# A change to a kernel

A Trainium2 kernel in raw Bass. Each change is traced through the code before it is run; then its result is given, and at the end why.

## The inputs

From the reference program:

~~~python
D_MODEL = 1024
BATCH = 1
SEQ = 256
DEPTH = 2
HEAD_DIM = 64
D_FF = 2816
MACARON_WEIGHT = 0.5
NORM_EPS = 1e-6
QBLK = 128
GATHER_QBLK = 16
NEG_INF = -1e30
FORCE_SCORE = 1e9
REL_BUCKETS = 32
REL_MAX_DIST = 1024
A_SLOT = 0
C_SLOT = 8
D_SLOT = 16
REL_SLOTS = 24
A_HEADS = 8
A_KV_HEADS = 2
A_WINDOW = 128
B_HEADS = 8
MLA_Q_RANK = 256
MLA_KV_RANK = 128
MLA_NOPE = 64
MLA_ROPE = 32
MLA_V = 64
ROPE_THETA = 10000.0
C_HEADS = 8
C_KV_HEADS = 2
CMP_BLOCK = 32
CMP_STRIDE = 16
CMP_HIDDEN = 256
SEL_BLOCK = 64
SEL_TOPK = 8
NSA_WINDOW = 256
D_HEADS = 8
MOBA_BLOCK = 256
MOBA_TOPK = 3
AB_COLS = (A_HEADS * HEAD_DIM, A_KV_HEADS * HEAD_DIM, A_KV_HEADS * HEAD_DIM, MLA_Q_RANK, MLA_KV_RANK, MLA_ROPE)
CD_COLS = (C_HEADS * HEAD_DIM,) + (C_KV_HEADS * HEAD_DIM,) * 6 + (3 * C_HEADS,) + (D_HEADS * HEAD_DIM,) * 3
AB_OUT = A_HEADS * HEAD_DIM + B_HEADS * MLA_V
CD_OUT = C_HEADS * HEAD_DIM + D_HEADS * HEAD_DIM
kernel_name = 'hybrid_swa_mla_nsa_moba_macaron'
def setup_inputs(seed: int = 0) -> dict:
    key = jax.random.key(seed)
    keys = iter(jax.random.split(key, 64))
    def normal(shape, scale):
        return scale * jax.random.normal(next(keys), shape, jnp.float32)
    def dense(fan_in, fan_out):
        return normal((fan_in, fan_out), fan_in ** -0.5)
    def gain(n):
        return 1.0 + normal((n,), 0.05)
    def add_ffn(d, prefix):
        d[prefix + '_pre'] = gain(D_MODEL)
        d[prefix + '_post'] = gain(D_MODEL)
        d[prefix + '_wg'] = dense(D_MODEL, D_FF)
        d[prefix + '_wu'] = dense(D_MODEL, D_FF)
        d[prefix + '_wd'] = dense(D_FF, D_MODEL)
    d = {}
    d['x'] = normal((BATCH, SEQ, D_MODEL), 1.0)
    d['rel_bias_table'] = normal((REL_BUCKETS, REL_SLOTS), 0.3)
    add_ffn(d, 'l0_ffn1')
    d['l0_mix_pre'] = gain(D_MODEL)
    d['l0_mix_post'] = gain(D_MODEL)
    d['l0_w_in'] = dense(D_MODEL, sum(AB_COLS))
    d['l0_sinks'] = normal((A_HEADS,), 0.5)
    d['l0_mla_q_norm'] = gain(MLA_Q_RANK)
    d['l0_mla_w_uq'] = dense(MLA_Q_RANK, B_HEADS * (MLA_NOPE + MLA_ROPE))
    d['l0_mla_kv_norm'] = gain(MLA_KV_RANK)
    d['l0_mla_w_ukv'] = dense(MLA_KV_RANK, B_HEADS * (MLA_NOPE + MLA_V))
    d['l0_w_out'] = dense(AB_OUT, D_MODEL)
    add_ffn(d, 'l0_ffn2')
    add_ffn(d, 'l1_ffn1')
    d['l1_mix_pre'] = gain(D_MODEL)
    d['l1_mix_post'] = gain(D_MODEL)
    d['l1_w_in'] = dense(D_MODEL, sum(CD_COLS))
    d['l1_nsa_pe_k'] = normal((CMP_BLOCK, HEAD_DIM), 0.3)
    d['l1_nsa_pe_v'] = normal((CMP_BLOCK, HEAD_DIM), 0.3)
    d['l1_nsa_wk1'] = dense(CMP_BLOCK * HEAD_DIM, CMP_HIDDEN)
    d['l1_nsa_wk2'] = dense(CMP_HIDDEN, HEAD_DIM)
    d['l1_nsa_wv1'] = dense(CMP_BLOCK * HEAD_DIM, CMP_HIDDEN)
    d['l1_nsa_wv2'] = dense(CMP_HIDDEN, HEAD_DIM)
    d['l1_w_out'] = dense(CD_OUT, D_MODEL)
    add_ffn(d, 'l1_ffn2')
    return d
def setup_inputs(seed=0):
    import zlib
    import numpy as np
    out = dict(_drawn_inputs(seed))
    spreads = {}
    factors = {'l0_sinks': 7.022,
     'l0_ffn2_post': 3.419,
     'l1_ffn1_post': 3.712,
     'l1_nsa_pe_k': 5.097,
     'l1_ffn2_pre': 2.966,
     'l1_ffn2_post': 4.397,
     'l1_mix_post': 3.24}
    for name, (base, spread) in spreads.items():
        noise = np.random.default_rng([zlib.crc32(name.encode()), seed]).standard_normal(out[name].shape)
        drawn = base * np.exp(spread * noise) if base else spread * noise
        out[name] = jnp.asarray(drawn.astype(out[name].dtype))
    for name, factor in factors.items():
        out[name] = (out[name] * factor).astype(out[name].dtype)
    return out
~~~

## The kernel

This version passes the check below. Parts that the changes do not touch are left out, as marked.

~~~python
import math
from contextlib import ExitStack
import numpy as np
import concourse.bass as bass
from concourse import mybir
F32 = mybir.dt.float32
F32R = mybir.dt.float32r
ALU = mybir.AluOpType
ACT = mybir.ActivationFunctionType
AX = mybir.AxisListType.X
P = 128
SEQ = 256
TILES = SEQ // P
# ... lines 14 to 18 left out
HEAD = 64
# ... lines 20 to 23 left out
CMP_BLOCK, CMP_STRIDE, CMP_HID = 32, 16, 256
NCMP = (SEQ - CMP_BLOCK) // CMP_STRIDE + 1
# ... lines 26 to 29 left out
FC = FB // P
# ... lines 31 to 47 left out
def trunk(nc, a, out):
# ... lines 49 to 91 left out
    with ExitStack() as ctx:
# ... lines 93 to 96 left out
        ps = ctx.enter_context(nc.psum_tensor("ps", [P, 8, 512], F32))
# ... lines 98 to 108 left out
        xt_lo = sb("xt_lo", [P, KD, SEQ], F32R)
        gpost = sb("gpost", [P, D])
        h = sb("h", [P, TILES, FB])
        with nc.sbuf_tensor("moba_k", [P, 4, SEQ], F32) as moba_k:
            pass
        ht_hi = sb("ht_hi", [P, FC, SEQ], F32R)
        ht_lo = sb("ht_lo", [P, FC, SEQ], F32R)
        bias = sb("bias", [P, 2 * HEADS, SEQ])
        with nc.sbuf_tensor("end_hi", [P, DOWN], F32R) as end_hi, nc.sbuf_tensor("end_lo", [P, DOWN], F32R) as end_lo, \
                nc.sbuf_tensor("end_ht", [P, 2, FC, SEQ], F32R) as end_ht:
            pass
        heads = sb("heads", [P, 2 * DOWN])
        logit = sb("logit", [P, 3, SEQ])
        probt = sb("probt", [P, 3, SEQ])
        ident = sb("ident", [P, P])
        causal = sb("causal", [P, SEQ])
        cmp_off = sb("cmp_off", [P, TILES, CPAD])
        cmp_ok = sb("cmp_ok", [P, TILES, CPAD])
        grows = sb("grows", [G_ROWS, P])
        gcol = sb("gcol", [P, G_ROWS])
        table = sb("table", [BUCKETS, SLOTS])
        neg_table = sb("neg_table", [SLOTS, BUCKETS])
        half = sb("half", [P, 1])
        spare = sb("spare", [P, 1])
        sumsq = sb("sumsq", [P, n_ss])
        meansq = sb("meansq", [P, n_rstd])
        rstd = sb("rstd", [P, n_rstd])
        low = sb("low", [P, len(ATT) * UNITS])
        total = sb("total", [P, len(ATT) * UNITS])
        share = sb("share", [P, len(ATT) * UNITS])
        cmp_low = sb("cmp_low", [P, TILES, HEADS])
        cmp_sum = sb("cmp_sum", [P, TILES, HEADS])
        neg_sinks = sb("neg_sinks", [P, HEADS])
        sinks = sb("sinks", [P, HEADS])
        sink_exp = sb("sink_exp", [P, UNITS])
        gate = sb("gate", [P, TILES, 3 * HEADS])
        rope_cs = sb("rope_cs", [P, TILES, ROPE])
        w2k = sb("w2k", [P, 2, 2, HEAD])
        w2v = sb("w2v", [P, 2, HEAD])
        hid = sb("hid", [P, 2, 2 * NCMP])
        ROW = SEQ + P
        rows_dram = nc.dram_tensor("bias_rows", [SLOTS, ROW], F32, kind="Internal").ap()
        qk = heads[:, 0:10 * SEQ].rearrange("p (s c) -> p s c", s=10)
        val = heads[:, 10 * SEQ:14 * SEQ].rearrange("p (t c) -> p t c", t=TILES)
        val2 = heads[:, 14 * SEQ:16 * SEQ].rearrange("p (t a c) -> p t a c", t=TILES, a=2)
        end_ht_hi, end_ht_lo = end_ht[:, 0, :, :], end_ht[:, 1, :, :]
        grows0 = probt[0:8, 0, 0:P]
        stage = xn
        bias_rows = logit[0:SLOTS, :, :].rearrange("p t c -> p (t c)")[:, 0:ROW]
        attn = raw_down[:, :].rearrange("p (t c) -> p t c", t=TILES)
        latent = val2[:, :, :, :].rearrange("p t a c -> p t (a c)")[:, :, 0:MLA_KV + ROPE]
        mla_qt = bias[:, HEADS:2 * HEADS, :]
        mla_kt = qk
        lat_hi = down_hi[:, 0:3 * SEQ].rearrange("p (k t) -> p k t", k=3)
# ... lines 163 to 168 stand in the diff
        zv = probt[:, :, :].rearrange("p a b -> p (a b)")[:, 0:480].rearrange("p (m g c) -> p m g c", m=16, g=2)
        vcmp = h[:, :, :].rearrange("p g (a d) -> p g a d", a=4)
        branch = h[:, :, :].rearrange("p t c -> p (t c)").rearrange("p (h d) -> p h d", h=HEADS)
        def bias_of_slot(slot, keys):
            first = bias[:, slot, keys - 1:keys]
            return bass.AP(tensor=first.tensor, offset=first.offset, ap=[list(first.ap[0]), [-1, keys]])
        def score_bank(u):
            return ps[:, u % 3, :]
        def turned_bank(u):
            return ps[:, 3 + u % 3, :]
        def prob_slot(u):
            return logit[:, u % 6, :] if u % 6 < 3 else gpost[:, (u % 6 - 3) * SEQ:(u % 6 - 2) * SEQ]
        def probt_slot(u):
            return probt[:, u % 4, :] if u % 4 < 3 else gpost[:, 3 * SEQ:4 * SEQ]
        x_landed = [[sem(f"x_landed{t}_{part}") for part in range(2)] for t in range(TILES)]
        first_landed = [[sem(f"first_landed{n}_{i}") for i in range(m)] for n, m in enumerate(FIRST_PIECES)]
        first_hi, first_lo = sem("first_hi"), sem("first_lo")
        small_landed, gains_landed = sem("small_landed"), sem("gains_landed")
        main_landed = [sem("main_landed0"), sem("main_landed1")]
        down_landed = sem("down_landed")
        gpost_landed = sem("gpost_landed")
        rows_stored, first_bias_landed, bias_landed = sem("rows_stored"), sem("first_bias_landed"), sem("bias_landed")
        main_hi, main_lo = sem("main_hi"), sem("main_lo")
        d_hi, d_lo = sem("d_hi"), sem("d_lo")
        end_ready, end_h, end_l = sem("end_ready"), sem("end_h"), sem("end_l")
        const_step, table_loaded = sem("const_step"), sem("table_loaded")
        ss_ready, ms_ready, rstd_ready = sem("ss_ready"), sem("ms_ready"), sem("rstd_ready")
        y_ready = sem("y_ready")
        y_scaled, x_new = sem("y_scaled"), sem("x_new")
        xt_ready, xt_h, xt_done = sem("xt_ready"), sem("xt_h"), sem("xt_done")
        prep_ready, prep_done = sem("prep_ready"), sem("prep_done")
        t_ready, t_hi, t_done = sem("t_ready"), sem("t_hi"), sem("t_done")
        gu_ready, silu_done, h_ready = sem("gu_ready"), sem("silu_done"), sem("h_ready")
        ht_ready, ht_h, ht_l = sem("ht_ready"), sem("ht_h"), sem("ht_l")
        down_used = sem("down_used")
        rows_step = sem("rows_step")
        proj_ready, proj_out = sem("proj_ready"), sem("proj_out")
        rope_step = sem("rope_step")
        scores_ready, logits_ready, probs_ready = sem("scores_ready"), sem("logits_ready"), sem("probs_ready")
        pt_ready, pt_copied = sem("pt_ready"), sem("pt_copied")
        pv_ready, head_out, share_step = sem("pv_ready"), sem("head_out"), sem("share_step")
        sink_added, sink_done = sem("sink_added"), sem("sink_done")
        z_hi, z_lo = sem("z_hi"), sem("z_lo")
        hid_ready, hid_done, hid_turned = sem("hid_ready"), sem("hid_done"), sem("hid_turned")
        hid_summed, hid_low = sem("hid_summed"), sem("hid_low")
        hid_spread, hid_zero = sem("hid_spread"), sem("hid_zero")
        cmp_kv_ready, cmp_kv_done, vcmp_zero = sem("cmp_kv_ready"), sem("cmp_kv_done"), sem("vcmp_zero")
        cmp_s_ready, cmp_step, cmp_e, cmp_p_ready = sem("cmp_s_ready"), sem("cmp_step"), sem("cmp_e"), sem("cmp_p_ready")
        neg_sinks_ready, q_zeroed = sem("neg_sinks_ready"), sem("q_zeroed")
        cmp_t_ready, cmp_t_done, cmp_o_ready = sem("cmp_t_ready"), sem("cmp_t_done"), sem("cmp_o_ready")
        gate_exp, gate_done = sem("gate_exp"), sem("gate_done")
        stored = sem("stored")
        block = ctx.enter_context(nc.Block())
        scale_a = -HEAD ** -0.5
# ... lines 223 to 264 left out
        def z_part(i, low):
            wide = down_hi[:, 1024 * i:1024 * (i + 1)].rearrange("p (m c) -> p m c", c=64)
            return wide[:, :, 32 * low:32 * low + 2 * NCMP].rearrange("p m (g c) -> p m g c", g=2)
        def cmp_view(t):
            return hid_rows[:, t, :, :, 0:CPAD].rearrange("p g a c -> p (g a) c")
# ... lines 270 to 285 left out
        def load_x(queue, t):
            for part in range(2):
                cols = slice(part * 512, part * 512 + 512)
# ... lines 289 to 293 left out
        def _(sp):
            def ffn_main(w, j, n):
                cols = bass.ds(j * FB, FB) if not isinstance(j, int) else slice(j * FB, (j + 1) * FB)
# ... lines 297 to 304 left out
            def ffn_down(w, j):
                rows = a[f"{w}_wd"].rearrange("(j c p) n -> j p c n", p=P, c=FC)
                src = rows[j] if isinstance(j, int) else rows[bass.ds(j, 1)].rearrange("o p c n -> (o p) c n")
# ... lines 308 to 380 left out
            for t in range(TILES):
                for part in range(2):
                    sp.wait_ge(x_new, 4 * (len(STAGES) - 1) + 2 * t + part + 1)
                    cols = slice(part * 512, part * 512 + 512)
# ... lines 385 to 387 left out
        def _(pool):
# ... lines 389 to 431 left out
            def rope():
                parts = [slice(i * (ROPE // 2), (i + 1) * (ROPE // 2)) for i in range(2)]
# ... lines 434 to 490 left out
        def _(act):
# ... lines 492 to 620 left out
            def project_out(j0, s_no, copies, tiles=range(TILES)):
                for t in tiles:
                    r = rstd_base[f"pre{s_no}"] + t
                    act.wait_ge(rstd_ready, r + 1)
                    act.wait_ge(proj_ready, j0 + t + 1)
                    for dst, src in copies(t):
                        act.activation(dst, src, ACT.Copy, scale=rstd[:, r:r + 1]).then_inc(proj_out, 1)
            def exps(*names):
                base = UNITS * ATT[names[0]]
                for u in range(base, base + UNITS * len(names)):
# ... lines 631 to 636 left out
                    if u < UNITS and n % HEADS == HEADS - 1:
                        act.wait_ge(sink_added, t + 1)
                        cols = slice(HEADS * t, HEADS * (t + 1))
# ... lines 640 to 643 left out
            j0 = proj_base["w_in0"]
            split_main(n0 + 1, which=(1,))
            project_out(j0, 1, lambda t: [(stage[:, t, 0:256], ps[:, 4 + t, 0:256]),
# ... lines 647 to 649 left out
            for r, (src, width) in enumerate([(stage[:, 0, 0:256], MLA_Q), (stage[:, 1, 0:256], MLA_Q),
# ... lines 651 to 656 left out
            project_out(j0 + 2, 1, lambda t: [(stage[:, t, 640:768], ps[:, 2 + t, 0:P]),
                                              (stage[:, t, 768:1024], ps[:, 2 + t, P:3 * P])])
# ... lines 659 to 664 left out
            project_out(j0 + 4, 1, lambda t: [(stage[:, t, 256:640], ps[:, t, 0:384])])
            lat, j0 = rstd_base["lat"], proj_base["up"]
            act.wait_ge(rstd_ready, lat + 4)
            act.wait_ge(t_ready, job_base["qa"] + 2)
            for t in range(TILES):
                act.wait_ge(proj_ready, j0 + t + 1)
                for b in range(2):
                    act.activation(mla_q[:, t, 4 * b:4 * b + 4, :],
                                   ps[:, 2 + 2 * t + b, 0:384].rearrange("p (h c) -> p h c", h=4), ACT.Copy,
                                   scale=rstd[:, lat + t:lat + t + 1]).then_inc(proj_out, 1)
            exps("swa")
            split_main(n0 + 4)
            for t in range(TILES):
                act.wait_ge(proj_ready, j0 + 2 + t + 1)
                scale = rstd[:, lat + 2 + t:lat + 3 + t]
                for b in range(2):
                    kv = ps[:, 2 * t + b, :].rearrange("p (h c) -> p h c", h=4)
                    act.activation(mla_k[:, t, 4 * b:4 * b + 4, 0:NOPE], kv[:, :, 0:NOPE], ACT.Copy, scale=scale)\
                       .then_inc(proj_out, 1)
                    act.activation(val[:, t, 256 * b:256 * b + 256].rearrange("p (h c) -> p h c", h=4),
                                   kv[:, :, NOPE:2 * NOPE], ACT.Copy, scale=scale).then_inc(proj_out, 1)
            exps("mla")
            split_main(n0 + 5)
            act.wait_ge(pv_ready, 2 * UNITS)
            load_gpost("l0_mix")
            load_bias(act, HEADS, 2 * HEADS, bias_landed)
            for t in range(TILES):
                turned_hi("out0", t)
            join(1, lambda: split_main(n0 + 6))
            ffn(1, 2)
            ffn(2, 3)
            n0 = first_block["l1_mix"]
            j0 = proj_base["w_in1"]
            split_main(n0 + 1, which=(1,))
            project_out(j0, 4, lambda t: [(stage[:, t, 512:896], ps[:, 4 + t, 0:384]),
                                          (val2[:, t, 0, :], ps[:, 4 + t, 384:512])])
            split_main(n0 + 2)
            project_out(j0 + 2, 4, lambda t: [(stage[:, t, 0:512], ps[:, 2 + t, :])], tiles=(0,))
            for i, z in enumerate((zk, zv)):
                act.wait_ge(t_done, job_base[("kvk", "kvv")[i]] + 1)
                act.activation(z_part(i, 0), z, ACT.Copy).then_inc(z_hi, 1)
            project_out(j0 + 2, 4, lambda t: [(stage[:, t, 0:512], ps[:, 2 + t, :])], tiles=(1,))
            split_main(n0 + 3)
            split_main(n0 + 4)
            project_out(j0 + 4, 4, lambda t: [(stage[:, t, 896:1024], ps[:, 4 + t, 0:P]),
                                              (val2[:, t, 1, :], ps[:, 4 + t, P:2 * P]),
                                              (gate[:, t, :], ps[:, 4 + t, 2 * P:2 * P + 24])])
            def silu_hidden(i):
                act.wait_ge(hid_summed, i + 1)
                act.activation(logit[0:2 * NCMP, i, :], logit[0:2 * NCMP, i, :], ACT.Silu).then_inc(hid_done, 1)
            silu_hidden(0)
            split_main(n0 + 5)
            act.wait_ge(t_ready, job_base["qc"] + 2)
            project_out(j0 + 6, 4, lambda t: [(stage[:, t, 0:512], ps[:, 2 + t, :])], tiles=(0,))
            split_main(n0 + 6)
            project_out(j0 + 6, 4, lambda t: [(stage[:, t, 0:512], ps[:, 2 + t, :])], tiles=(1,))
# ... lines 721 to 733 stand in the diff
                job = job_base["kd"] + i
                act.wait_ge(t_ready, job + 1)
                act.wait_ge(t_done, job)
                act.activation(moba_k[:, 2 * i:2 * i + 2, :], t_bank_two(job), ACT.Copy).then_inc(t_done, 1)
            project_out(j0 + 10, 4, lambda t: [(val[:, t, :], ps[:, 2 + t, :])], tiles=(1,))
            split_main(n0 + 9)
            exps("slc", "win", "moba")
            act.wait_ge(pv_ready, UNITS * len(ATT))
            load_gpost("l1_mix")
            for t in range(TILES):
                turned_hi("out1", t)
            join(4, lambda: split_main(n0 + 10))
            ffn(3, 5)
        @block.tensor
        def _(pe):
            def mm(dst, lhs, rhs, start, stop):
                return pe.matmul(dst, lhs, rhs, start=start, stop=stop, skip_group_check=True)
            def three(dst, lhs_hi, lhs_lo, rhs_hi, rhs_lo, start, stop):
                mm(dst, lhs_hi, rhs_hi, start, False)
                mm(dst, lhs_hi, rhs_lo, False, False)
                return mm(dst, lhs_lo, rhs_hi, False, stop)
            def turn(job, parts):
                in_bank = [j for j in range(job) if t_banks[j] == t_banks[job]]
                if in_bank:
                    pe.wait_ge(t_done, in_bank[-1] + 1)
                for dst, src in parts:
                    ins = pe.transpose(dst, src, ident[0:src.shape[0], 0:src.shape[0]])
                ins.then_inc(t_ready, 1)
            def turn_pairs(name, source, count):
                for k in range(count):
                    bank = t_bank(job_base[name] + k)
                    turn(job_base[name] + k, [(bank[:, t * P:(t + 1) * P], source(t, k)) for t in range(TILES)])
            def turn_two(job, source, rows=P):
                turn(job, [(t_bank_two(job)[0:rows, i, t * P:(t + 1) * P], source(t, i))
                           for i in range(2) for t in range(TILES)])
            def turn_four(name, at):
                for i in range(2):
                    turn_two(job_base[name] + i, lambda t, k: stage[:, t, at + (2 * i + k) * P:at + (2 * i + k + 1) * P])
            def turn_whole(src, t, name, before=lambda k: None):
                for group in XT_GROUPS:
                    before(group[-1])
                    for k in group:
                        ins = pe.transpose(xt_bank(name, t, k), src[:, t, k * P:(k + 1) * P], ident[:, :])
                    ins.then_inc(xt_ready, 1)
            def turn_x(s_no, t):
                def x_is_new(k):
                    if s_no == 0:
                        pe.wait_ge(x_landed[t][k // (KD // 2)], 16)
                    else:
                        pe.wait_ge(x_new, 4 * (s_no - 1) + 2 * t + k // (KD // 2) + 1)
                turn_whole(x, t, f"norm{s_no}", x_is_new)
            def product(n, t, width, bank, lo=None, chunks=None, midway={}):
                for k in range(KD):
# ... lines 787 to 800 left out
            def ffn(u, s_no, aside=None):
# ... lines 802 to 805 left out
                def gate_up(jc, g, between=None, tiles=range(TILES)):
                    n = n0 + jc
                    first = isinstance(jc, int) and jc == 0
                    for t in tiles:
# ... lines 810 to 824 left out
                def rows_product(jc, t, part, operands):
                    hi, lo, w_down_hi, w_down_lo = operands
                    for c in range(FC):
                        cols = slice(c * D + part * 512, c * D + part * 512 + 512)
# ... lines 829 to 833 left out
                def down(jc, g, tiles=range(TILES)):
                    pe.wait_ge(ht_l, g(d0 + jc + 1, 1))
                    for part in range(2):
                        pe.wait_ge(d_lo, g(2 * (d0 + jc) + part + 1, 2))
                        for t in tiles:
                            ins = rows_product(jc, t, part, usual)
                    if TILES - 1 in tiles:
# ... lines 841 to 862 left out
                gate_up(FBLOCKS - 1, fixed, tiles=(0,))
                down(FBLOCKS - 2, fixed, tiles=(0,))
                turn_end(0)
                gate_up(FBLOCKS - 1, fixed, tiles=(1,))
# ... lines 867 to 869 left out
                down(FBLOCKS - 2, fixed, tiles=(1,))
# ... lines 871 to 882 left out
            def attention(*parts):
                base = UNITS * ATT[parts[0][0]]
                count = UNITS * len(parts)
                def scores(u):
# ... lines 887 to 890 left out
                    mm(score_bank(u)[:, 0:P * (t + 1)], q_of(hh)[:, t * P:(t + 1) * P], k_of(hh)[:, 0:P * (t + 1)],
# ... lines 892 to 903 left out
                def values(u):
# ... lines 905 to 911 left out
                    for kt in range(t + 1):
                        ins = mm(ps[:, 6 + t, hh * HEAD:(hh + 1) * HEAD], probt_slot(u)[:, kt * P:(kt + 1) * P],
# ... lines 914 to 949 left out
            def turn_k_and_latents():
                pe.wait_ge(proj_out, OUT["w_in0"][1])
                turn_pairs("ka", lambda t, k: stage[:, t, 768:768 + P], 1)
                turn_pairs("lat", lambda t, k: stage[:, t, k * P:(k + 1) * P] if k < 2 else latent[:, t, 0:P], 3)
# ... lines 954 to 959 left out
            for t in range(TILES):
                for b in range(2):
                    for k in range(2):
                        cols = slice(k * 768 + b * 384, k * 768 + b * 384 + 384)
# ... lines 964 to 969 left out
            attention(("swa", lambda hh: qk[:, hh, :], lambda hh: qk[:, 8, :],
                       lambda kt, hh: stage[:, kt, 896 + HEAD * (hh // 4):896 + HEAD * (hh // 4) + HEAD]))
            pe.wait_ge(pt_copied, UNITS)
            pe.wait_ge(logits_ready, UNITS)
            for t in range(TILES):
                for b in range(2):
                    cols = slice(1536 + b * 512, 1536 + b * 512 + 512)
# ... lines 977 to 979 left out
            for i, src in enumerate((mla_q, mla_k)):
# ... lines 981 to 983 left out
                for hh in range(0, HEADS, 2):
                    if i == 0 and hh == 0:
                        pe.wait_ge(head_out, OUT_BEFORE["mla"])
                    turn_two(job_base["mla"] + (HEADS * i + hh) // 2, lambda t, k: src[:, t, hh + k, :], rows=MLA_K)
            pe.wait_ge(t_done, job_base["mla"] + 8)
            attention(("mla", lambda hh: mla_qt[0:MLA_K, hh, :], lambda hh: mla_kt[0:MLA_K, hh, :],
                       lambda kt, hh: val[:, kt, hh * HEAD:(hh + 1) * HEAD]))
            pe.wait_ge(head_out, OUT_BEFORE["slc0"])
            w_out("out0", n0 + 4, 1)
            ffn(1, 2)
            ffn(2, 3)
            n0 = first_block["l1_mix"]
            j0 = proj_base["w_in1"]
            project(n0, j0 + 0, 512, 4, s_no=4)
            def turn_compressed_inputs():
                pe.wait_ge(proj_out, OUT["w_in1"][0])
                turn_pairs("kvk", lambda t, k: stage[:, t, 512:512 + P], 1)
                turn_pairs("ks", lambda t, k: stage[:, t, 768:768 + P], 1)
                turn_pairs("kvv", lambda t, k: stage[:, t, 512 + P:512 + 2 * P], 1)
            project(n0 + 1, j0 + 2, 512, 2, between=turn_compressed_inputs)
            def hidden(i, n, bank):
                pe.wait_ge(z_lo, i + 1)
                for m in range(16):
                    if m % 8 == 0:
                        pe.wait_ge(main_lo, 2 * n + 1 + m // 8)
                    both = down_hi[:, 1024 * i + 64 * m:1024 * i + 64 * (m + 1)]
                    cols = slice(m * CMP_HID, (m + 1) * CMP_HID)
                    mm(ps[0:64, bank, 0:CMP_HID], both, w_hi[:, n % 2, cols], m == 0, False)
                    ins = mm(ps[0:64, bank, 0:CMP_HID], both, w_lo[:, n % 2, cols], False, m == 15)
                ins.then_inc(hid_ready, 1)
            hidden(0, n0 + 2, 0)
            def turn_q():
                pe.wait_ge(proj_out, OUT["w_in1"][1])
                turn_four("qc", 0)
            project(n0 + 3, j0 + 4, 280, 4, between=turn_q)
            def turn_hidden(i, bank):
                pe.wait_ge(hid_done, i + 1)
                for c in range(2):
                    ins = pe.transpose(ps[:, bank, c * 2 * NCMP:(c + 1) * 2 * NCMP],
                                       logit[0:2 * NCMP, i, c * P:(c + 1) * P], ident[0:2 * NCMP, 0:2 * NCMP])
                ins.then_inc(hid_turned, 1)
            def turn_window_keys_and_hidden():
                pe.wait_ge(proj_out, OUT["w_in1"][2])
                turn_pairs("kw", lambda t, k: stage[:, t, 896:1024], 1)
                turn_hidden(0, 1)
            project(n0 + 4, j0 + 6, 512, 2, between=turn_window_keys_and_hidden)
            pe.wait_ge(hid_spread, 1)
            for c in range(2):
                ins = mm(ps[:, 0, 0:2 * NCMP], w2k[:, c, :, :].rearrange("p a d -> p (a d)"), hid[:, c, :], c == 0, c == 1)
            ins.then_inc(cmp_kv_ready, 1)
            pe.wait_ge(t_done, job_base["kw"] + 1)
            hidden(1, n0 + 5, 6)
            def compressed_scores_and_hidden():
                pe.wait_ge(cmp_kv_done, 2)
                for t in range(TILES):
                    for hh in range(HEADS):
                        ins = mm(ps[:, t, hh * CPAD:(hh + 1) * CPAD], qk[:, hh, t * P:(t + 1) * P], kcmp, True, True)
                    ins.then_inc(cmp_s_ready, 1)
                turn_hidden(1, 7)
            project(n0 + 6, j0 + 8, 512, 4, between=compressed_scores_and_hidden)
# ... lines 1044 to 1050 stand in the diff
                for t in range(TILES):
                    pe.wait_ge(cmp_p_ready, t + 1)
                    for g in range(2):
                        ins = pe.transpose(ps[:, t, g * P:(g + 1) * P],
                                           hid_rows[:, t, g, :, :].rearrange("p a c -> p (a c)"), ident[:, :])
                    ins.then_inc(cmp_t_ready, 1)
                pe.wait_ge(cmp_kv_done, 6)
                turn_four("qd", 0)
            def turn_last_keys():
                pe.wait_ge(proj_out, OUT["w_in1"][4])
                turn_four("kd", 512)
            def compressed_values():
                for t in range(TILES):
                    pe.wait_ge(cmp_t_done, t + 1)
                    for g in range(2):
                        ins = mm(ps[:, 4 + t, g * 256:(g + 1) * 256], probt[:, t, g * P:(g + 1) * P],
                                 vcmp[:, g, :, :].rearrange("p a d -> p (a d)"), True, True)
                    ins.then_inc(cmp_o_ready, 1)
            pe.wait_ge(proj_out, OUT["w_in1"][3])
            project(n0 + 7, j0 + 10, 512, 2, between=turn_compressed_probs_and_q,
                    beside={3: turn_last_keys, 6: compressed_values})
            pe.wait_ge(proj_out, OUT["w_in1"][5])
            attention(("slc", lambda hh: qk[:, hh, :], lambda hh: qk[:, 8, :],
                       lambda kt, hh: val2[:, kt, 0, HEAD * (hh // 4):HEAD * (hh // 4) + HEAD]),
                      ("win", lambda hh: qk[:, hh, :], lambda hh: qk[:, 9, :],
                       lambda kt, hh: val2[:, kt, 1, HEAD * (hh // 4):HEAD * (hh // 4) + HEAD]),
                      ("moba", lambda hh: moba_q[:, 4 * (hh % 2) + hh // 2, :], lambda hh: moba_k[:, hh // 2, :],
                       lambda kt, hh: val[:, kt, hh * HEAD:(hh + 1) * HEAD]))
            pe.wait_ge(head_out, OUT_BEFORE["end"])
            w_out("out1", n0 + 8, 4)
            ffn(3, 5)
        @block.vector
        def _(dve):
            outs = [0]
            shares = [0]
            def split_main(n, hi=None, which=(0, 1)):
                for i in which:
                    part = pieces(n)[i]
                    dve.wait_ge(main_hi, (2 * n + 1 if hi is None else hi) + i)
                    dve.tensor_tensor(part(w_lo), part(raw), part(w_hi).bitcast(F32), ALU.subtract).then_inc(main_lo, 1)
            def turned_lo(name, t, gain=None, chunks=range(KD)):
                for k in chunks:
                    group = next(group for group in XT_GROUPS if k in group)
                    if k == group[0]:
                        dve.wait_ge(xt_h, 16 * TURNS[name] + 8 * t + group[-1] + 1)
                    hi = xt_hi[:, k, t * P:(t + 1) * P].bitcast(F32)
                    lo = xt_lo[:, k, t * P:(t + 1) * P]
                    if gain is None:
                        ins = dve.tensor_tensor(lo, xt_bank(name, t, k), hi, ALU.subtract)
                    else:
                        ins = dve.scalar_tensor_tensor(lo, xt_bank(name, t, k), gcol[:, gain + k:gain + k + 1], hi,
                                                       ALU.mult, ALU.subtract)
                    ins.then_inc(xt_done, 1)
            def turned_plain(name, count, dst, scale=1.0):
# ... lines 1105 to 1108 left out
            def turned_q(name, half_of, slots_of):
                for i in range(2):
                    job = job_base[name] + i
                    dve.wait_ge(t_ready, job + 1)
                    for par in range(2):
                        rows = slice(64 * half_of(i, par), 64 * half_of(i, par) + 64)
                        ins = dve.tensor_scalar(slots_of(i, par)[rows, :, :], t_bank_two(job)[64 * par:64 * par + 64, :, :],
# ... lines 1116 to 1122 left out
            def y_scale(s_no, t):
# ... lines 1124 to 1127 left out
                for part in range(2):
                    cols = slice(part * 512, part * 512 + 512)
# ... lines 1130 to 1132 left out
            def x_update(s_no, t):
                r = rstd_base[f"post{s_no}"]
                dve.wait_ge(rstd_ready, r + t + 1)
                for part in range(2):
                    cols = slice(part * 512, part * 512 + 512)
# ... lines 1138 to 1155 left out
            def ffn(u, s_no, aside=None):
# ... lines 1157 to 1162 left out
                def turn_h(jc, g):
# ... lines 1164 to 1167 left out
                    rows = h[:, :, :].rearrange("p t (c r) -> p t c r", c=FC)
                    for q in range(4):
                        for b in range(4):
                            ins = dve.transpose(turned[32 * b:32 * b + 32, :, :, 32 * q:32 * q + 32],
                                                rows[32 * q:32 * q + 32, :, :, 32 * b:32 * b + 32])
# ... lines 1173 to 1177 left out
                def turned_end(t):
                    dve.wait_ge(*((end_h, u + 1), (ht_h, d0 + FBLOCKS))[t])
                    cols = slice(t * P, (t + 1) * P)
# ... lines 1181 to 1222 left out
            def attention(*parts):
                base = UNITS * ATT[parts[0][0]]
                count = UNITS * len(parts)
                def logits(u):
# ... lines 1227 to 1236 left out
                    if name == "swa" and hh == HEADS - 1:
                        dve.wait_ge(logits_ready, u + 1)
                        cols = slice(u + 1 - HEADS, u + 1)
# ... lines 1240 to 1258 left out
            def finish_plain(name, col, extra=None, gate_no=None, add=False):
                def finish(t):
                    cols = slice(UNITS * ATT[name] + HEADS * t, UNITS * ATT[name] + HEADS * (t + 1))
# ... lines 1262 to 1271 left out
                    weights = spread(share[:, cols], [P, HEADS, HEAD])
# ... lines 1273 to 1319 left out
            turned_by_group("qa")
            dve.wait_ge(neg_sinks_ready, 1)
            dve.wait_ge(first_bias_landed, 16)
            dve.wait_ge(d_lo, 2 * FBLOCKS)
            attention(("swa", lambda hh, keys: bias_of_slot(hh, keys), finish_plain("swa", 0, extra=True)))
            for i, (dst, scale) in enumerate(((mla_qt, -MLA_K ** -0.5), (mla_kt, 1.0))):
                if i == 0:
                    split_main(n0 + 4, which=(0,))
                for hh in range(0, HEADS, 2):
                    job = job_base["mla"] + (HEADS * i + hh) // 2
                    dve.wait_ge(t_ready, job + 1)
                    dve.tensor_scalar(dst[0:MLA_K, hh:hh + 2, :], t_bank_two(job)[0:MLA_K, :, :], scale, None, ALU.mult)\
                       .then_inc(t_done, 1)
            attention(("mla", lambda hh, keys: causal[:, SEQ - keys:SEQ], finish_plain("mla", 512)))
            turned_lo("out0", 0)
            split_main(n0 + 4, which=(1,))
            turned_lo("out0", 1)
            split_main(n0 + 5)
            join(1, lambda: split_main(n0 + 6))
            ffn(1, 2)
            ffn(2, 3)
            n0 = first_block["l1_mix"]
            split_main(n0 + 1, which=(1,))
            split_main(n0 + 2)
            def add_places(i, z):
                job = job_base[("kvk", "kvv")[i]]
                dve.wait_ge(t_ready, job + 1)
                pe_cols = gcol[:, (G_PEK, G_PEV)[i]:(G_PEK, G_PEV)[i] + 16]
                for par in range(2):
                    for g in range(2):
                        rows = slice(64 * par, 64 * par + 64)
                        src = t_bank(job)[64 * g:64 * g + 64, :]
                        src = bass.AP(tensor=src.tensor, offset=src.offset + par,
                                      ap=[list(src.ap[0]), [2, 16], [CMP_STRIDE, NCMP]])
                        ins = dve.tensor_tensor(z[rows, :, g, :], src, spread(pe_cols[rows, :], [64, 16, NCMP]), ALU.add)
                ins.then_inc(t_done, 1)
            def z_low(i, z):
                dve.wait_ge(z_hi, i + 1)
                dve.tensor_tensor(z_part(i, 1), z, z_part(i, 0).bitcast(F32), ALU.subtract).then_inc(z_lo, 1)
            add_places(0, zk)
            turned_plain("ks", 1, lambda k: qk[:, 8, :])
            z_low(0, zk)
            add_places(1, zv)
            z_low(1, zv)
            split_main(n0 + 3)
            def sum_hidden(i, bank):
                dve.wait_ge(hid_ready, i + 1)
                dve.tensor_copy(logit[0:2 * NCMP, 2, :], ps[32:32 + 2 * NCMP, bank, 0:CMP_HID]).then_inc(hid_low, 1)
                dve.wait_ge(hid_low, i + 1)
                dve.tensor_tensor(logit[0:2 * NCMP, i, :], ps[0:2 * NCMP, bank, 0:CMP_HID], logit[0:2 * NCMP, 2, :],
                                  ALU.add).then_inc(hid_summed, 1)
            sum_hidden(0, 0)
            split_main(n0 + 4)
# ... lines 1373 to 1378 stand in the diff
            split_main(n0 + 5)
            dve.wait_ge(cmp_kv_ready, 1)
            dve.wait_ge(hid_zero, 1)
            for g in range(2):
                rows = slice(64 * g, 64 * g + 64)
                dve.tensor_copy(kcmp[rows, 0:NCMP], ps[rows, 0, g * NCMP:(g + 1) * NCMP]).then_inc(cmp_kv_done, 1)
            split_main(n0 + 6)
# ... lines 1386 to 1402 stand in the diff
                off = cmp_off[:, t, :].unsqueeze(1).to_broadcast([P, HEADS, CPAD])
                dve.tensor_tensor(cmp_view(t), ps[:, t, 0:HEADS * CPAD].rearrange("p (q c) -> p q c", c=CPAD), off,
                                  ALU.add).then_inc(cmp_step, 1)
                dve.wait_ge(cmp_step, 3 * t + 1)
                dve.tensor_reduce(cmp_low[:, t, :], cmp_view(t), AX, ALU.min).then_inc(cmp_step, 1)
                dve.wait_ge(cmp_step, 3 * t + 2)
                dve.tensor_tensor(cmp_view(t), cmp_view(t), spread(cmp_low[:, t, :], [P, HEADS, CPAD]), ALU.subtract)\
                   .then_inc(cmp_step, 1)
            dve.wait_ge(gate_exp, 2)
            dve.tensor_scalar(gate[:, :, :], gate[:, :, :], 1.0, None, ALU.add).then_inc(gate_done, 1)
            dve.wait_ge(gate_done, 1)
            dve.reciprocal(gate[:, :, :], gate[:, :, :]).then_inc(gate_done, 1)
            dve.wait_ge(gate_done, 2)
            for t in range(TILES):
                dve.wait_ge(cmp_e, t + 1)
                link(dve.tensor_reduce(cmp_sum[:, t, :], cmp_view(t), AX, ALU.add))
                ok = cmp_ok[:, t, :].unsqueeze(1).to_broadcast([P, HEADS, CPAD])
# ... lines 1420 to 1425 stand in the diff
                dve.tensor_copy(probt[:, t, :], ps[:, t, 0:SEQ]).then_inc(cmp_t_done, 1)
            dve.wait_ge(q_zeroed, 6)
            turned_q("qd", lambda i, par: par, lambda i, par: moba_q[:, 4 * par + 2 * i:4 * par + 2 * i + 2, :])
            dve.wait_ge(d_lo, 6 * FBLOCKS)
            for t in range(TILES):
                dve.wait_ge(cmp_o_ready, t + 1)
                outs[0] += 1
                dve.tensor_tensor(attn[:, t, 0:512].rearrange("p (h d) -> p h d", h=HEADS),
                                  ps[:, 4 + t, :].rearrange("p (h d) -> p h d", h=HEADS),
                                  spread(cmp_sum[:, t, :], [P, HEADS, HEAD]), ALU.mult).then_inc(head_out, 1)
            dve.wait_ge(head_out, outs[0])
            dve.wait_ge(bias_landed, 16)
            attention(("slc", lambda hh, keys: bias_of_slot(hh, keys), finish_plain("slc", 0, gate_no=1, add=True)),
                      ("win", lambda hh, keys: bias_of_slot(hh, keys), finish_plain("win", 0, gate_no=2, add=True)),
                      ("moba", lambda hh, keys: bias_of_slot(HEADS + hh, keys), finish_plain("moba", 512)))
            for t in range(TILES):
                turned_lo("out1", t)
            split_main(n0 + 9)
            join(4, lambda: split_main(n0 + 10))
            ffn(3, 5)
def rope_tables():
    inv = (np.float32(10000.0) ** (-np.arange(0, ROPE, 2, dtype=np.float32) / np.float32(ROPE))).astype(np.float32)
    angle = np.arange(SEQ, dtype=np.float32)[:, None] * inv[None, :]
    return np.concatenate([np.cos(angle), np.sin(angle)], axis=1).astype(np.float32)
_INS = ["x", "rel_bias_table"]
for _s in STAGES:
    _INS += [f"{_s}_pre", f"{_s}_post"]
    if _s in FFNS:
        _INS += [f"{_s}_wg", f"{_s}_wu", f"{_s}_wd"]
_INS += ["l0_w_in", "l0_sinks", "l0_mla_q_norm", "l0_mla_w_uq", "l0_mla_kv_norm", "l0_mla_w_ukv", "l0_w_out",
         "l1_w_in", "l1_nsa_pe_k", "l1_nsa_pe_v", "l1_nsa_wk1", "l1_nsa_wk2", "l1_nsa_wv1", "l1_nsa_wv2", "l1_w_out"]
def kernel(**inputs):
    import concourse.bacc as bacc
    from concourse.bass_utils import run_bass_kernel_spmd
    nc = bacc.Bacc("TRN2", target_bir_lowering=False, num_devices=1)
    arrays, args = {}, {}
    given = {name: np.ascontiguousarray(inputs[name]) for name in _INS}
    given["rope_tables"] = rope_tables()
    for name, value in given.items():
        arrays[f"in_{name}"] = value
        args[name] = nc.dram_tensor(f"in_{name}", value.shape, mybir.dt.from_np(value.dtype), kind="ExternalInput").ap()
    out = nc.dram_tensor("out_0", (1, SEQ, D), F32, kind="ExternalOutput").ap()
    trunk(nc, args, out)
    result = run_bass_kernel_spmd(nc, [arrays], core_ids=[0])
    return result.results[0]["out_0"]
~~~

## The check

Each version is built for the chip and then run in the instruction-level simulator with its race detector on. The run must end, and the outputs must be finite and agree with the reference within bounds. A version can fail by a data race, a semaphore race, a deadlock, NaN or inf, wrong values, a read of memory that it has not written, or a refusal by the build. The simulator fills memory that was never written with NaN and refuses most reads of bytes that still belong to an earlier tile.

## Change 1, to the kernel above

~~~diff
--- before.py
+++ after.py
@@ -163,6 +163,7 @@
         lat_lo = down_lo[:, 0:3 * SEQ].rearrange("p (k t) -> p k t", k=3)
         hid_rows = gpost[:, 0:512].rearrange("p (a b j c) -> p a b j c", a=2, b=2, j=4)
         kcmp = gpost[:, 512:512 + CPAD]
+        hid_cols = probt[:, 0:2, :].rearrange("p a b -> p (a b)").rearrange("p (a b j c) -> p a b j c", a=2, b=2, j=4)
         mla_q = xn[:, :, 0:HEADS * MLA_K].rearrange("p t (h c) -> p t h c", h=HEADS)
         mla_k = bias[:, 0:6, :].rearrange("p a b -> p (a b)").rearrange("p (t h c) -> p t h c", t=TILES, h=HEADS)
         zk = logit[:, :, :].rearrange("p a b -> p (a b)")[:, 0:480].rearrange("p (m g c) -> p m g c", m=16, g=2)
@@ -721,13 +722,14 @@
             split_main(n0 + 7)
             silu_hidden(1)
             act.wait_ge(t_ready, job_base["kw"] + 1)
-            project_out(j0 + 8, 4, lambda t: [(stage[:, t, 512:1024], ps[:, 4 + t, :])])
+            project_out(j0 + 8, 4, lambda t: [(stage[:, t, 512:1024], ps[:, 4 + t, :])], tiles=(0,))
             for t in range(TILES):
                 act.wait_ge(proj_out, OUT["w_in1"][2])
                 act.activation(gate[:, t, :], gate[:, t, :], ACT.Exp, scale=-1.0).then_inc(gate_exp, 1)
             for t in range(TILES):
                 act.wait_ge(cmp_step, 3 * t + 3)
                 act.activation(cmp_view(t), cmp_view(t), ACT.Exp, scale=-1.0).then_inc(cmp_e, 1)
+            project_out(j0 + 8, 4, lambda t: [(stage[:, t, 512:1024], ps[:, 4 + t, :])], tiles=(1,))
             split_main(n0 + 8)
             project_out(j0 + 10, 4, lambda t: [(val[:, t, :], ps[:, 2 + t, :])], tiles=(0,))
             for i in range(2):
@@ -1044,7 +1046,7 @@
             pe.wait_ge(hid_spread, 5)
             for g in range(2):
                 for c in range(2):
-                    ins = mm(ps[:, 6, g * HEAD:(g + 1) * HEAD], hid_rows[:, c, g, :, :].rearrange("p a c -> p (a c)"),
+                    ins = mm(ps[:, 6, g * HEAD:(g + 1) * HEAD], hid_cols[:, c, g, :, :].rearrange("p a c -> p (a c)"),
                              w2v[:, c, :], c == 0, c == 1)
             ins.then_inc(cmp_kv_ready, 1)
             def turn_compressed_probs_and_q():
@@ -1373,6 +1375,7 @@
             dve.wait_ge(q_zeroed, 4)
             turned_by_group("qc")
             dve.memset(vcmp, 0.0).then_inc(vcmp_zero, 1)
+            dve.memset(hid_cols[:, :, :, :, :], 0.0).then_inc(vcmp_zero, 1)
             turned_plain("kw", 1, lambda k: qk[:, 9, :])
             dve.wait_ge(hid_turned, 1)
             dve.tensor_copy(hid[:, :, :], ps[:, 1, 0:4 * NCMP].rearrange("p (c r) -> p c r", c=2)).then_inc(hid_spread, 1)
@@ -1386,17 +1389,12 @@
             sum_hidden(1, 6)
             split_main(n0 + 7)
             dve.wait_ge(hid_turned, 2)
+            dve.wait_ge(vcmp_zero, 2)
             for c in range(2):
                 for g in range(2):
                     at = (2 * c + g) * NCMP
-                    dve.tensor_copy(hid_rows[:, c, g, :, 0:NCMP],
+                    dve.tensor_copy(hid_cols[:, c, g, :, 0:NCMP],
                                     ps[:, 7, at:at + NCMP].unsqueeze(1).to_broadcast([P, 4, NCMP])).then_inc(hid_spread, 1)
-            dve.wait_ge(cmp_kv_ready, 2)
-            dve.wait_ge(vcmp_zero, 1)
-            for j in range(4):
-                rows = slice(32 * j, 32 * j + 32)
-                dve.tensor_copy(vcmp[rows, :, j, :], ps[rows, 6, 0:2 * HEAD].rearrange("p (g d) -> p g d", g=2))\
-                   .then_inc(cmp_kv_done, 1)
             dve.wait_ge(const_step, N_CONST)
             for t in range(TILES):
                 dve.wait_ge(cmp_s_ready, t + 1)
@@ -1420,6 +1418,11 @@
                 dve.tensor_tensor(cmp_view(t), cmp_view(t), ok, ALU.mult).then_inc(cmp_p_ready, 1)
                 link(dve.reciprocal(cmp_sum[:, t, :], cmp_sum[:, t, :]))
                 link(dve.tensor_tensor(cmp_sum[:, t, :], cmp_sum[:, t, :], gate[:, t, 0:HEADS], ALU.mult))
+            dve.wait_ge(cmp_kv_ready, 2)
+            for j in range(4):
+                rows = slice(32 * j, 32 * j + 32)
+                dve.tensor_copy(vcmp[rows, :, j, :], ps[rows, 6, 0:2 * HEAD].rearrange("p (g d) -> p g d", g=2))\
+                   .then_inc(cmp_kv_done, 1)
             split_main(n0 + 8)
             for t in range(TILES):
                 dve.wait_ge(cmp_t_ready, t + 1)
~~~

### Trace

1. The diff, in order.
 - New name `hid_cols`: `probt[:, 0:2, :]` seen as [P, 2, 2, 4, 32], 512 F32 columns, no new storage.
 - ACT: `project_out(j0 + 8, ...)` is cut. Tile 0 (bank 4) stays; tile 1 (bank 5, `stage[:, 1, 512:1024]`) goes after the gate and `cmp_view` exponentials.
 - PE: the four value products into bank 6 read `hid_cols`.
 - DVE: a memset of `hid_cols`, second increment of `vcmp_zero`.
 - DVE: a wait for `vcmp_zero` 2; hidden copies go to `hid_cols`; the `cmp_kv_ready` 2 wait and four `vcmp` copies leave.
 - DVE: those come back after the `cmp_p_ready` loop, before `split_main(n0 + 8)`.

2. Does the memset destroy live `zv`, which holds columns 0 to 479 of `probt`? ACT reads `zv` and raises `z_hi` to 2. DVE's `z_low(1, zv)` waits for that value, then reads `zv`. The memset follows many DVE instructions later. `turned_by_group("qc")`, ahead of the memset, waits for `t_ready` from transposes that PE issues only after waiting for `main_lo` of `split_main(n0 + 3)`, which DVE raises after `z_low(1, zv)`, so the old read precedes the overwrite. PE's hidden products read `down_hi`, not `zv`.

3. Who writes all that PE reads? The memset covers 2·2·4·32 = 512 columns. Copies fill 0:15 of each 32-column group, with (c,g) = (0,0), (0,1), (1,0), (1,1) reading bank 7 at 0, 15, 30, 45. Columns 15:32 stay zero. The Vector page warns that DRAIN does not make a same-engine read-after-write safe; here `dve.wait_ge(vcmp_zero, 2)` orders memset before copies. `hid_spread` was 1 and becomes 5, PE's awaited number. Both operands remain F32. The memset has four contiguous free dimensions, within the 4-D operand encoding that the SBUF page gives.

4. Who overwrites `hid_cols` next? `dve.tensor_copy(probt[:, t, :], ps[:, t, 0:SEQ])` does, now after `cmp_kv_ready` 2, raised by the last product reading `hid_cols`. The wait moved but still stands ahead of both copies.

5. Does early work on `cmp_view` lose protection? It writes `hid_rows` in `gpost`, no longer read by the value product. DVE passed `hid_zero` 1 before the `kcmp` copies, so zeroing precedes it. The compressed transposes read padding columns too; their zeroing instruction is left out, but nothing printed now dirties the padding. `kcmp` begins at column 512, outside `hid_rows`.

6. Can the later `vcmp` copies be too late? `cmp_kv_done` gets 2 from `kcmp` and 4 from them. `compressed_scores_and_hidden` asks for 2. `turn_compressed_probs_and_q` takes `cmp_p_ready` 1 and 2, raised before the moved block, then asks for 6. `cmp_kv_ready` 2 comes from PE before `project(n0 + 7)`, so no cycle closes. `vcmp_zero` 2 also covers the first memset, and `compressed_values` follows the wait for 6. PE does not write bank 6 again before that wait; the transposes ahead of it write banks 0 and 1.

7. Does ACT now block PE? After tile 0, ACT needs `cmp_step` 3, then 6. Those need `cmp_s_ready` 1 and 2, issued by the callback between products of `project(n0 + 6)`; the callback also needs `hid_done` 2, raised before ACT reaches tile 0. DVE needs `hid_turned` 2 from the same callback. None needs tile 1 evacuated. ACT afterwards takes tile 1, `split_main(n0 + 8)` and later work.

8. Does anybody rely on `cmp_p_ready` to imply bank 5 was read? Previously `cmp_e` followed both evacuations; now only tile 0. The transposes go to banks 0 and 1, and `project(n0 + 7)` to banks 2 and 3. The `qd` bank table is left out; its wait for `cmp_kv_done` 6 fits bank 6 but does not prove it. `turn_last_keys` waits for `OUT["w_in1"][4]`, which includes tile 1, and `compressed_values` into bank 5 comes later. The `stage` half written by tile 1 had its last `kw` reader ordered by the `t_ready` wait, and `qd` reads columns 0:512.

9. Does `proj_out` become ambiguous? All increments stay on ACT, in unchanged count and order. The gate's `OUT["w_in1"][2]` is behind the stream at that point. PSUM readers in the softmax: DVE reads bank 0 or 1 after its `cmp_s_ready`, while PE goes on to other banks (bank 1 after the first, then banks 7, 5, 6 and 2).

10. The riskiest new access is the memset and reuse of `probt`; `z_hi` 2, the `t_ready` wait ahead of the memset, `vcmp_zero` 2 and `cmp_kv_ready` 2 close it. The residue is the left-out bank table and Pool body. The printed lines forecast a clean run.

Verdict before the run: it passes the check (chance of passing: 84 in 100).

### Result

The version passed the check. It also gave the right result on a Trainium2 chip.

## Why change 1 passed

A near version failed with a data race:

~~~text
RaceCondition: Single-core race (core 0)
WRITE(gpost) without proper synchronization with prior op WRITE(gpost) which is DVE instruction #1054, but this WRITE is only synchronized with DVE instructions through #1051.
Prior Instruction I-7265 : DVE TensorCopy wait:S[hid_turned]>=2 out=[dt.float32@gpost_set:[[1024, 128], [32, 4], [1, 15]]] in=[dt.float32@ps_set+3584:[[4096, 128], [0, 4], [1, 15]]]  update:S[hid_spread]++1
Current Instruction I-7271 : DVE TensorTensor wait:S[cmp_s_ready]>=1 out=[dt.float32@gpost_set:[[1024, 128], [32, 8], [1, 16]]] in=[dt.float32@ps_set:[[4096, 128], [1, 128]], dt.float32@cmp_off_set:[[32, 128], [0, 8], [1, 16]]] op=AluOpType.add  update:S[cmp_step]++1
~~~

From that version to this one:

~~~diff
--- before.py
+++ after.py
@@ -164,4 +164,5 @@
         hid_rows = gpost[:, 0:512].rearrange("p (a b j c) -> p a b j c", a=2, b=2, j=4)
         kcmp = gpost[:, 512:512 + CPAD]
+        hid_cols = probt[:, 0:2, :].rearrange("p a b -> p (a b)").rearrange("p (a b j c) -> p a b j c", a=2, b=2, j=4)
         mla_q = xn[:, :, 0:HEADS * MLA_K].rearrange("p t (h c) -> p t h c", h=HEADS)
         mla_k = bias[:, 0:6, :].rearrange("p a b -> p (a b)").rearrange("p (t h c) -> p t h c", t=TILES, h=HEADS)
@@ -1046,5 +1047,5 @@
             for g in range(2):
                 for c in range(2):
-                    ins = mm(ps[:, 6, g * HEAD:(g + 1) * HEAD], hid_rows[:, c, g, :, :].rearrange("p a c -> p (a c)"),
+                    ins = mm(ps[:, 6, g * HEAD:(g + 1) * HEAD], hid_cols[:, c, g, :, :].rearrange("p a c -> p (a c)"),
                              w2v[:, c, :], c == 0, c == 1)
             ins.then_inc(cmp_kv_ready, 1)
@@ -1375,4 +1376,5 @@
             turned_by_group("qc")
             dve.memset(vcmp, 0.0).then_inc(vcmp_zero, 1)
+            dve.memset(hid_cols[:, :, :, :, :], 0.0).then_inc(vcmp_zero, 1)
             turned_plain("kw", 1, lambda k: qk[:, 9, :])
             dve.wait_ge(hid_turned, 1)
@@ -1388,8 +1390,9 @@
             split_main(n0 + 7)
             dve.wait_ge(hid_turned, 2)
+            dve.wait_ge(vcmp_zero, 2)
             for c in range(2):
                 for g in range(2):
                     at = (2 * c + g) * NCMP
-                    dve.tensor_copy(hid_rows[:, c, g, :, 0:NCMP],
+                    dve.tensor_copy(hid_cols[:, c, g, :, 0:NCMP],
                                     ps[:, 7, at:at + NCMP].unsqueeze(1).to_broadcast([P, 4, NCMP])).then_inc(hid_spread, 1)
             dve.wait_ge(const_step, N_CONST)
@@ -1417,5 +1420,4 @@
                 link(dve.tensor_tensor(cmp_sum[:, t, :], cmp_sum[:, t, :], gate[:, t, 0:HEADS], ALU.mult))
             dve.wait_ge(cmp_kv_ready, 2)
-            dve.wait_ge(vcmp_zero, 1)
             for j in range(4):
                 rows = slice(32 * j, 32 * j + 32)
~~~

The fragile place is `cmp_view(t)`, which lies in `hid_rows`, hence in `gpost`. Before the change, DVE copied the turned hidden rows there and then waited for `cmp_kv_ready` 2. PE raises that only after `hid_spread` 5 and its products, so the wait proved that the four copies had finished and that PE had read them. The change moves it behind the softmax work.

In the near version the copies still wrote `hid_rows`. The message names I-7265, the copy from bank 7 offset 0 (3584 = 7·512), and I-7271, the first `cmp_view` add. Both write `gpost` from column 0, and DVE was synchronized only through #1051 while the copy is #1054. `cmp_s_ready` 1 does not depend on the copy. The message gives the deciding rule: a later DVE write needs synchronization with a prior DVE write of the same bytes, even though both are on the same engine.

Here `dve.tensor_copy(hid_cols[:, c, g, :, 0:NCMP],` writes `probt`, and PE reads `hid_cols`, so the early `cmp_view` writes meet neither. `dve.wait_ge(vcmp_zero, 2)` orders the new memset before the copies. The moved `cmp_kv_ready` 2 wait still precedes the later `probt[:, t, :]` copies.

The trace in hindsight. The forecast was right. Step 5 decided it, together with step 3: the early `cmp_view` writes meet no value-product operand, and the copies go to `hid_cols`. Step 5 argues from the PE read alone; it does not say that the removed wait had also ordered DVE's own copies before `cmp_view`, which is the pair in the message. Recounted: 512 columns, `hid_spread` 1 + 4 = 5, `cmp_kv_done` 2 + 4 = 6. Steps 5 and 8 rested partly on left-out lines, the zeroing of the padding and the `qd` bank table; step 9 used `OUT` values that are not printed. The passing run settles those doubts for the check.

To carry over. When a wait is moved later past writes to a reused buffer, list every earlier access that the wait had ordered, the same engine's as well as the other engine's, and check that each now has another buffer, another wait or, on the same engine, an explicit drain.
